# MoE tail: expert outputs stored, gathered back, added to the residual and squared as whole rows instead of three column groups

A Trainium2 kernel in raw Bass, reviewed for correctness before it was run.

## The reference

~~~python
import functools
import jax, jax.numpy as jnp
from jax import lax
import numpy as np
D_MODEL = 2048
BATCH = 1
SEQ = 256
DEPTH = 2
HEAD_DIM = 128
N_HEADS = D_MODEL // HEAD_DIM
MIX_WIDTH = N_HEADS * HEAD_DIM
N_SB_HEADS = N_HEADS // 2
N_FOX_HEADS = N_HEADS - N_SB_HEADS
SB_WIDTH = N_SB_HEADS * HEAD_DIM
FOX_WIDTH = N_FOX_HEADS * HEAD_DIM
P_IN = 3 * SB_WIDTH + 4 * FOX_WIDTH + N_FOX_HEADS
D_FF = (11 * D_MODEL) // 4
N_EXPERTS = 8
TOP_K = 2
D_FF_EXPERT = D_MODEL // 2
BLOCK_Q = 128
N_QUERY_CHUNKS = 8
NORM_EPS = 1e-6
kernel_name = "hybrid_stickbreak_fox_moe_trunk"
def rmsnorm(x, g):
    xf = x.astype(jnp.float32)
    y = xf * lax.rsqrt(jnp.mean(xf * xf, axis=-1, keepdims=True) + NORM_EPS)
    return (y * g.astype(jnp.float32)).astype(x.dtype)
def head_rmsnorm(o, g):
    b, s, w = o.shape
    h = w // HEAD_DIM
    return rmsnorm(o.reshape(b, s, h, HEAD_DIM), g.reshape(h, HEAD_DIM)).reshape(b, s, w)
def split_heads(t):
    b, s, w = t.shape
    return t.reshape(b, s, w // HEAD_DIM, HEAD_DIM)
def to_query_blocks(t):
    b, s, h, d = t.shape
    return t.reshape(b, s // BLOCK_Q, BLOCK_Q, h, d).transpose(1, 0, 3, 2, 4)
def from_query_blocks(o):
    nb, b, h, q, d = o.shape
    return o.transpose(1, 0, 3, 2, 4).reshape(b, nb * q, h * d)
def causal_sweep(block_fn, per_block, s_len):
    nb = s_len // BLOCK_Q
    starts = jnp.arange(nb, dtype=jnp.int32) * BLOCK_Q
    n_chunks = min(N_QUERY_CHUNKS, nb)
    outs = []
    for c in range(n_chunks):
        b0 = (c * nb) // n_chunks
        b1 = ((c + 1) * nb) // n_chunks
        xs = tuple(a[b0:b1] for a in per_block) + (starts[b0:b1],)
        outs.append(lax.map(functools.partial(block_fn, key_len=b1 * BLOCK_Q), xs))
    return jnp.concatenate(outs, axis=0)
def stick_breaking_attention(q, k, v):
    s_len = q.shape[1]
    kh = k.transpose(0, 2, 1, 3)
    vh = v.transpose(0, 2, 1, 3)
    scale = HEAD_DIM ** -0.5
    r = jnp.arange(BLOCK_Q)
    tri_incl = (r[:, None] >= r[None, :]).astype(jnp.float32)
    def block(args, key_len):
        q_blk, t0 = args
        nk = key_len // BLOCK_Q
        kk = kh[:, :, :key_len]
        vv = vh[:, :, :key_len]
        z = jnp.einsum('bhqd,bhkd->bhqk', q_blk, kk,
                       preferred_element_type=jnp.float32) * scale
        q_pos = t0 + jnp.arange(BLOCK_Q)
        mask = jnp.arange(key_len)[None, :] < q_pos[:, None]
        sp = jnp.where(mask, jax.nn.softplus(z), 0.0)
        b, h, nq, _ = sp.shape
        sp_b = sp.reshape(b, h, nq, nk, BLOCK_Q)
        within = jnp.einsum('bhqnj,js->bhqns', sp_b, tri_incl)
        nb_idx = jnp.arange(nk)
        strict = (nb_idx[:, None] > nb_idx[None, :]).astype(jnp.float32)
        after = jnp.einsum('bhqn,nm->bhqm', jnp.sum(sp_b, axis=-1), strict)
        rev = (within + after[..., None]).reshape(b, h, nq, key_len)
        w = jnp.exp(jnp.where(mask, z - rev, -jnp.inf))
        return jnp.einsum('bhqk,bhkd->bhqd', w.astype(vv.dtype), vv)
    out = causal_sweep(block, (to_query_blocks(q),), s_len)
    return from_query_blocks(out)
def forgetting_attention(q, k, v, log_f):
    b, s_len, h, _ = q.shape
    nb = s_len // BLOCK_Q
    kh = k.transpose(0, 2, 1, 3)
    vh = v.transpose(0, 2, 1, 3)
    c = lax.cumsum(log_f, axis=1).transpose(0, 2, 1)
    c_blocks = c.reshape(b, h, nb, BLOCK_Q).transpose(2, 0, 1, 3)
    scale = HEAD_DIM ** -0.5
    def block(args, key_len):
        q_blk, c_q, t0 = args
        kk = kh[:, :, :key_len]
        vv = vh[:, :, :key_len]
        logits = jnp.einsum('bhqd,bhkd->bhqk', q_blk, kk,
                            preferred_element_type=jnp.float32) * scale
        logits = logits + c_q[..., :, None] - c[:, :, None, :key_len]
        q_pos = t0 + jnp.arange(BLOCK_Q)
        mask = jnp.arange(key_len)[None, :] <= q_pos[:, None]
        p = jax.nn.softmax(jnp.where(mask, logits, -jnp.inf), axis=-1)
        return jnp.einsum('bhqk,bhkd->bhqd', p.astype(vv.dtype), vv)
    out = causal_sweep(block, (to_query_blocks(q), c_blocks), s_len)
    return from_query_blocks(out)
def hybrid_mixer(a, w_in, b_forget, q_norm, k_norm, sb_out_norm, fox_out_norm, w_out):
    proj = a @ w_in
    offs = [SB_WIDTH, 2 * SB_WIDTH, 3 * SB_WIDTH,
            3 * SB_WIDTH + FOX_WIDTH, 3 * SB_WIDTH + 2 * FOX_WIDTH,
            3 * SB_WIDTH + 3 * FOX_WIDTH, 3 * SB_WIDTH + 4 * FOX_WIDTH]
    sb_q, sb_k, sb_v, fx_q, fx_k, fx_v, fx_g, fx_f = jnp.split(proj, offs, axis=-1)
    sb_o = stick_breaking_attention(split_heads(sb_q), split_heads(sb_k), split_heads(sb_v))
    sb_o = head_rmsnorm(sb_o, sb_out_norm)
    fq = rmsnorm(split_heads(fx_q), q_norm)
    fk = rmsnorm(split_heads(fx_k), k_norm)
    log_f = jax.nn.log_sigmoid((fx_f + b_forget).astype(jnp.float32))
    fox_o = forgetting_attention(fq, fk, split_heads(fx_v), log_f)
    fox_o = head_rmsnorm(fox_o, fox_out_norm) * jax.nn.sigmoid(fx_g)
    return jnp.concatenate([sb_o, fox_o], axis=-1) @ w_out
def swiglu(h, wg, wu, wd):
    return (jax.nn.silu(h @ wg) * (h @ wu)) @ wd
def moe_swiglu(h, router_w, wg, wu, wd):
    b, s, d = h.shape
    tokens = h.reshape(b * s, d)
    probs = jax.nn.softmax((tokens @ router_w).astype(jnp.float32), axis=-1)
    top_p, top_i = lax.top_k(probs, TOP_K)
    top_p = top_p / jnp.sum(top_p, axis=-1, keepdims=True)
    gates = jnp.sum(jax.nn.one_hot(top_i, N_EXPERTS, dtype=jnp.float32) * top_p[..., None],
                    axis=1).astype(tokens.dtype)
    y = jnp.zeros_like(tokens)
    for e in range(N_EXPERTS):
        y = y + gates[:, e:e + 1] * swiglu(tokens, wg[e], wu[e], wd[e])
    return y.reshape(b, s, d)
def setup_inputs(seed: int = 0) -> dict:
    key = jax.random.key(seed)
    ks = jax.random.split(key, 20)
    n_dense = (DEPTH + 1) // 2
    n_moe = DEPTH // 2
    nrm = jax.random.normal
    f32 = jnp.float32
    def gain(k, shape):
        return 1.0 + 0.02 * nrm(k, shape, f32)
    return {
        "x": nrm(ks[0], (BATCH, SEQ, D_MODEL), f32),
        "attn_norm": gain(ks[1], (DEPTH, D_MODEL)),
        "w_in": nrm(ks[2], (DEPTH, D_MODEL, P_IN), f32) * D_MODEL ** -0.5,
        "b_forget": 0.1 * nrm(ks[3], (DEPTH, N_FOX_HEADS), f32),
        "fox_q_norm": gain(ks[4], (DEPTH, HEAD_DIM)),
        "fox_k_norm": gain(ks[5], (DEPTH, HEAD_DIM)),
        "sb_out_norm": gain(ks[6], (DEPTH, SB_WIDTH)),
        "fox_out_norm": gain(ks[7], (DEPTH, FOX_WIDTH)),
        "w_out": nrm(ks[8], (DEPTH, MIX_WIDTH, D_MODEL), f32) * MIX_WIDTH ** -0.5,
        "ffn_norm": gain(ks[9], (DEPTH, D_MODEL)),
        "dense_w_gate": nrm(ks[10], (n_dense, D_MODEL, D_FF), f32) * D_MODEL ** -0.5,
        "dense_w_up": nrm(ks[11], (n_dense, D_MODEL, D_FF), f32) * D_MODEL ** -0.5,
        "dense_w_down": nrm(ks[12], (n_dense, D_FF, D_MODEL), f32) * D_FF ** -0.5,
        "router_w": nrm(ks[13], (n_moe, D_MODEL, N_EXPERTS), f32) * D_MODEL ** -0.5,
        "moe_w_gate": nrm(ks[14], (n_moe, N_EXPERTS, D_MODEL, D_FF_EXPERT), f32) * D_MODEL ** -0.5,
        "moe_w_up": nrm(ks[15], (n_moe, N_EXPERTS, D_MODEL, D_FF_EXPERT), f32) * D_MODEL ** -0.5,
        "moe_w_down": nrm(ks[16], (n_moe, N_EXPERTS, D_FF_EXPERT, D_MODEL), f32) * D_FF_EXPERT ** -0.5,
        "final_norm": gain(ks[17], (D_MODEL,)),
    }
def reference(x, attn_norm, w_in, b_forget, fox_q_norm, fox_k_norm, sb_out_norm,
              fox_out_norm, w_out, ffn_norm, dense_w_gate, dense_w_up, dense_w_down,
              router_w, moe_w_gate, moe_w_up, moe_w_down, final_norm):
    h = x
    for layer in range(DEPTH):
        a = rmsnorm(h, attn_norm[layer])
        h = h + hybrid_mixer(a, w_in[layer], b_forget[layer], fox_q_norm[layer],
                             fox_k_norm[layer], sb_out_norm[layer], fox_out_norm[layer],
                             w_out[layer])
        m = rmsnorm(h, ffn_norm[layer])
        i = layer // 2
        if layer % 2 == 0:
            h = h + swiglu(m, dense_w_gate[i], dense_w_up[i], dense_w_down[i])
        else:
            h = h + moe_swiglu(m, router_w[i], moe_w_gate[i], moe_w_up[i], moe_w_down[i])
    return rmsnorm(h, final_norm)
_drawn_inputs = setup_inputs
def setup_inputs(seed=0):
    import zlib
    import numpy as np
    out = dict(_drawn_inputs(seed))
    spreads = {}
    factors = {'fox_q_norm': 7.249, 'fox_k_norm': 4.584, 'fox_out_norm': 2.913, 'final_norm': 2.826}
    for name, (base, spread) in spreads.items():
        noise = np.random.default_rng([zlib.crc32(name.encode()), seed]).standard_normal(out[name].shape)
        drawn = base * np.exp(spread * noise) if base else spread * noise
        out[name] = __import__('jax').numpy.asarray(drawn.astype(out[name].dtype))
    for name, factor in factors.items():
        out[name] = (out[name] * factor).astype(out[name].dtype)
    return out
~~~

## The kernel before

This version passed the check below.

Parts that the change does not touch are left out, as marked.

~~~python
from contextlib import ExitStack
import concourse.bass as bass
from concourse import mybir
F32 = mybir.dt.float32
F32R = mybir.dt.float32r
U32 = mybir.dt.uint32
ALU = mybir.AluOpType
ACT = mybir.ActivationFunctionType
AX = mybir.AxisListType
P = 128
COLS = 512
BLOCKS = 2
UNIT_CHUNKS = 2
TILE_UNITS = 2
RAW_SLOTS = 4
SPLIT_SLOTS = 4
POOL_UNIT = 3
LEAD = 3
QUAD = 4
QUAD_PAIRS = 2
NEG = -1e30
EPS = 1e-6
# ... lines 23 to 37 left out
def trunk(nc, x, attn_norm, w_in, b_forget, fox_q_norm, fox_k_norm, sb_out_norm, fox_out_norm, w_out,
          ffn_norm, dense_w_gate, dense_w_up, dense_w_down, router_w, moe_w_gate, moe_w_up, moe_w_down,
          final_norm, out):
    D = x.shape[2]
    DEPTH = w_in.shape[0]
    CH = D // P
    HEADS = sb_out_norm.shape[1] // P
    W = sb_out_norm.shape[1]
    EXPERTS = router_w.shape[2]
    F_EXP = moe_w_gate.shape[3]
    SCALE = float(P) ** -0.5
    assert x.shape[1] == BLOCKS * P and DEPTH == 2 and CH == 16 and HEADS == 8 and EXPERTS == 8
    NCOL = D // COLS
    GC = COLS // P
    JOB_UNITS = CH // UNIT_CHUNKS
# ... lines 53 to 57 left out
    NJ = len(jobs)
    PROJ_UNITS = NJ * JOB_UNITS
    out_units = [(c, u) for c in range(NCOL) for u in range(JOB_UNITS - 2)]
    out_units += [(c, u) for c in range(NCOL) for u in (JOB_UNITS - 2, JOB_UNITS - 1)]
    OUT_FIRST, OUT_LAST = (0, JOB_UNITS - 2), (JOB_UNITS - 3, JOB_UNITS - 1)
    ATT_UNITS = PROJ_UNITS + len(out_units)
    F_AT = 2 * JOB_UNITS
    DECAY_OUT, BIAS_IN = 5, {7: 2, 13: 3}
    quad_start = [(1 + max(j for j in range(NJ) if jobs[j][0] == q)) * JOB_UNITS for q in range(4)]
    PAIR_STEPS = {"scores": (2, 11), "second": (5, 14), "values": (6, 17), "turn": (9, 20)}
# ... lines 68 to 73 left out
    GROUPS = [dense_w_gate.shape[2] // COLS, EXPERTS * F_EXP // COLS]
    UP_UNITS, DOWN_UNITS = JOB_UNITS, GC // UNIT_CHUNKS
    GROUP_UNITS = 2 * UP_UNITS + NCOL * DOWN_UNITS
    TURN_AT = UP_UNITS + 1
    ffn_start = [ATT_UNITS, 2 * ATT_UNITS + GROUPS[0] * GROUP_UNITS]
    layer_start = [0, ATT_UNITS + GROUPS[0] * GROUP_UNITS]
    HALVES = F_EXP // COLS
# ... lines 81 to 84 left out
    PASS_UNITS = DOWN0 + len(down_units)
    PASS_TILES = PASS_UNITS // TILE_UNITS
# ... lines 87 to 90 left out
    MAX_PASSES = EXPERTS + (2 * BLOCKS * P - EXPERTS) // P
    TABLE = 16
    OWN_DVE_PASS = 5
    E_MAX = 1e19
    assert MAX_PASSES < TABLE and M0 % 8 == 0 and PASS_UNITS % 8 == 0
    groups_before = [0, GROUPS[0]]
    ATT_USES = (NJ + 2 * NCOL) // 2
    att_uses = [0, ATT_USES + 3 * GROUPS[0]]
    ffn_uses = [u + ATT_USES for u in att_uses]
    TURN_AT_END = {-6: 0, -4: 1, -2: 2}
    SPLIT_AT_END = {-5: 0, -3: 1, -1: 2}
    SQUARE_AT_END = {-4: 0, -2: 1}
    ROWS_AT_END = {-6: 0, -4: 1, -2: 2}
    SQUARE_FIRST, SQUARED_FIRST = {2: 0, 4: 1}, 5
    SILU_STEPS = 2 + BLOCKS
    OWN_DVE_GROUP = SILU_STEPS
    silu_at = {2 * UP_UNITS - 1: 0, 2 * UP_UNITS: 1, 2 * UP_UNITS + 2: 2, 2 * UP_UNITS + 4: 3}
    gexp = [0, 2 + GROUPS[0]]
    with ExitStack() as ctx:
        def sb(name, shape, dt=F32):
            return ctx.enter_context(nc.sbuf_tensor(name, shape, dt))
        def sem(name):
            return ctx.enter_context(nc.semaphore(name))
# ... lines 114 to 122 left out
        PW = 3 * P
# ... lines 124 to 146 left out
        NG_ATT, NG_FFN, NG_HEAD, NG_QK = 0, 2 * CH, 4 * CH, 4 * CH + 4 * HEADS
        NROWS = NG_QK + 4
# ... lines 149 to 176 left out
        slot_nrr, slot_gate = rt[:, 94:95], rt[:, 95:96]
        tv = sb("tv", [P, 2, 2, 3])
        slot_token = sb("slot_token", [P, 1], U32)
        home = sb("home", [P, 4], U32)
        hits = ob[:].rearrange("p a n -> p (a n)")[:, 0:TABLE * EXPERTS].rearrange("p (t e) -> p t e", t=TABLE)
        table_f = sb("table_f", [P, TABLE])
        table = sb("table", [P, TABLE + 1], mybir.dt.int32)
        flat = lambda t: t[:].rearrange("p c n -> p (c n)")
        x_hi, x_lo = (flat(t)[:, 0:D].rearrange("p (c n) -> p c n", c=CH) for t in (a_hi, a_lo))
        hT_h, hT_l = (flat(t)[:, D:D + F_EXP].rearrange("p (c n) -> p c n", n=P) for t in (a_hi, a_lo))
        y_out = nat[:, 0:2].rearrange("p a b n -> p (a b n)")
        x_rows = scr
        back = [flat(t).bitcast(F32).rearrange("p (b j n) -> p b j n", b=BLOCKS, j=2) for t in (o_hi, o_lo)]
        back = [back[0], back[1][:, :, :, 0:COLS], back[1][:, :, :, COLS:2 * COLS]]
        fin = [t[:].rearrange("p h n -> p (h n)") for t in (qT, kT)]
        gain_row = nat[:, 0:2].rearrange("p a b n -> p (a b n)")
        n_rows = [nat[:, 2], nat[:, 3]] + [t.rearrange("p (b n) -> p b n", b=BLOCKS) for t in fin]
        ncT = sb("ncT", [HEADS, BLOCKS * P])
        decay_dram = nc.dram_tensor("decay_dram", [DEPTH, HEADS, BLOCKS * P], F32)
        tokens_dram = nc.dram_tensor("tokens_dram", [BLOCKS * P, D], F32)
        Y_COLS = (slice(0, 2 * COLS), slice(2 * COLS, 3 * COLS), slice(3 * COLS, D))
        slots_dram = [nc.dram_tensor(f"slots_dram{n}", [MAX_PASSES * P, c.stop - c.start], F32)
                      for n, c in enumerate(Y_COLS)]
        acc = ctx.enter_context(nc.psum_tensor("acc", [P, 2, BLOCKS, COLS], F32))
        X = ctx.enter_context(nc.psum_tensor("X", [P, 4, COLS], F32))
        accs = acc[:].rearrange("p a b n -> p (a b) n")
        loaded = [sem(f"loaded{s}") for s in range(RAW_SLOTS)]
        hi_ready = sem("hi_ready")
        lo_ready = sem("lo_ready")
        pool_ready = sem("pool_ready")
        used = sem("used")
        free = [sem(f"free{s}") for s in range(2)]
        x_in = [sem(f"x_in{c}") for c in range(NCOL)]
        small_in = sem("small_in")
        fin_in = sem("fin_in")
# ... lines 212 to 265 left out
        oT_ready = sem("oT_ready")
        rt_ps = sem("rt_ps")
        rt_copied = sem("rt_copied")
        rtT_ps = sem("rtT_ps")
        rt_max = sem("rt_max")
        rt_exp = sem("rt_exp")
        chosen = sem("chosen")
        ranks_ps = sem("ranks_ps")
        table_ready = sem("table_ready")
        row_in = sem("row_in")
        n_ready = sem("n_ready")
        rows_out = sem("rows_out")
        last_out = sem("last_out")
        spare_in = sem("spare_in")
        transfer_may = sem("transfer_may")
        pick_ready = sem("pick_ready")
        gates_ready = sem("gates_ready")
        slots_ps = sem("slots_ps")
        gathered = sem("gathered")
        returned = [sem(f"returned{n}") for n in range(3)]
        h_added = sem("h_added")
        turned_ps = sem("turned_ps")
        turned_hi = sem("turned_hi")
        turned_lo = sem("turned_lo")
        slot_ready = sem("slot_ready")
        hT_ps = sem("hT_ps")
        hT_hi = sem("hT_hi")
        hT_ready = sem("hT_ready")
        act_own = sem("act_own")
        dve_own = sem("dve_own")
        pool_own = sem("pool_own")
        def pools(u):
# ... lines 298 to 307 left out
        def h_ready(eng, n, c):
# ... lines 309 to 312 left out
            else:
                eng.wait_ge(free[c % 2], ffn_uses[n // 2] - 1 + c // 2)
        block = ctx.enter_context(nc.Block())
        N_SMALL = 4 + 2 + DEPTH
        @block.sync
        def _(sp_):
# ... lines 319 to 332 left out
            for layer in range(DEPTH):
                tile = layer_start[layer] // TILE_UNITS
                for j, (_, _, col) in enumerate(jobs):
                    if layer == 0 and j == 0:
                        load(0, w_in[0, 0:COLS, col:col + COLS])
                        load_x(1)
                        sp_.wait_ge(small_in, 16 * N_SMALL)
                        for t in range(1, CH // GC):
                            load(t, w_in[0, t * COLS:(t + 1) * COLS, col:col + COLS])
                            if t + 1 < NCOL:
                                load_x(t + 1)
                        for l in range(DEPTH):
                            sp_.dma_start(thin[:, l], w_in[l].rearrange("(c p) n -> p c n", p=P)[:, :, 3 * W + 4 * W:])\
                               .then_inc(thin_in, 16)
                        sp_.dma_start(thin[:, 2], router_w[0].rearrange("(c p) n -> p c n", p=P)).then_inc(thin_in, 16)
                        continue
                    if j == DECAY_OUT:
                        sp_.wait_ge(decay_ready, layer + 1)
                        sp_.dma_start(decay_dram[layer], ncT[:]).then_inc(decay_out, 16)
                    if j in BIAS_IN:
                        quad = BIAS_IN[j]
                        n = 2 * layer + quad - 2
                        sp_.wait_ge(decay_out, 16 * (layer + 1))
                        if n:
                            sp_.wait_ge(m_ready, 2 * n)
                        rows_ = decay_dram[layer:layer + 1, QUAD * (quad - 2):QUAD * (quad - 1), :]
                        sp_.dma_start(fx_bias[:, :, 0:P], rows_[:, :, 0:P].broadcast_to([P, QUAD, P])).then_inc(bias_in, 16)
                        sp_.dma_start(fx_bias[:, :, P:PW], rows_.broadcast_to([P, QUAD, BLOCKS * P])).then_inc(bias_in, 16)
                    load_wide(tile + j * CH // GC, w_in[layer], slice(col, col + COLS))
                for n, (c, u) in enumerate(out_units):
                    if layer == DEPTH - 1 and n == len(out_units) // 2:
                        sp_.wait_ge(qkT_ps, 4 * DEPTH)
                        sp_.dma_start(gain_row, ffn_norm[1:2, :].broadcast_to([P, D])).then_inc(row_in, 16)
                    if n % TILE_UNITS == 0:
                        r = u * UNIT_CHUNKS * P
# ... lines 368 to 386 left out
                else:
                    wg, wu, wd = moe_w_gate[0], moe_w_up[0], moe_w_down[0]
                    load_wide(tile, wg[0], slice(0, COLS))
                    tile += CH // GC
                    sp_.wait_ge(rows_out, 16 * NCOL)
                    for half, t in enumerate(fin):
                        sp_.dma_start(t, final_norm.rearrange("(a n) -> a n", a=1)[:, half * (D // 2):(half + 1) * (D // 2)]
                                      .broadcast_to([P, D // 2])).then_inc(fin_in, 16)
                    sp_.wait_ge(table_ready, 1)
                    passes = sp_.value_load(table[0:1, TABLE:TABLE + 1], min_val=EXPERTS, max_val=MAX_PASSES)
                    def after_gate(e, i):
# ... lines 398 to 409 left out
                                t += 1
                        return t
                    with sp_.Fori(0, passes - 1) as i:
                        e = sp_.value_load(table[0:1, bass.ds(i, 1)], min_val=0, max_val=EXPERTS - 1)
                        t = after_gate(e, i)
                        e = sp_.value_load(table[0:1, bass.ds(i + 1, 1)], min_val=0, max_val=EXPERTS - 1)
                        load_wide(t, wg[e], slice(0, COLS), PASS_TILES, i)
                    t = after_gate(e, passes - 1)
                    for n in range((LEAD + TILE_UNITS - 1) // TILE_UNITS):
                        low_ready(sp_, TILE_UNITS * (t + n - RAW_SLOTS) + TILE_UNITS - 1, PASS_UNITS, passes - 1)
                        sp_.dma_start(raw[:, (t + n) % RAW_SLOTS, 0, 0, 0:8], wd[0][0:P, 0:8])\
                           .then_inc(loaded[(t + n) % RAW_SLOTS], 16)
            sp_.wait_ge(free[1], passes * 4 + ffn_uses[1])
            sp_.dma_start(slots_dram[2][bass.ds((passes - 1) * P, P), :], y_out[:, 3 * COLS:D]).then_inc(last_out, 16)
            for b in range(BLOCKS):
                for n, half in enumerate((slice(0, D // 2), slice(D // 2, D))):
                    sp_.wait_ge(r_ready, 1 + 2 * b + n)
                    sp_.dma_start(out[0, b * P:(b + 1) * P, half], h[:, b, half]).then_inc(stored, 16)
            sp_.wait_ge(stored, 16 * 2 * BLOCKS)
        @block.gpsimd
        def _(pool):
            pool.memset(ident[:], 0.0).then_inc(pool_own, 1)
            pool.memset(ones[:], 1.0).then_inc(pool_own, 1)
            pool.memset(sb_off[:], 0.0).then_inc(pool_own, 1)
            pool.memset(fx_neg[:], 0.0).then_inc(pool_own, 1)
            pool.memset(epsc[:], EPS).then_inc(pool_own, 1)
# ... lines 436 to 444 left out
                                   fill=-1.0, base=0, pattern=[[1, P]], channel_multiplier=-1).then_inc(consts, 1)
                pool.affine_select(out=fx_neg[:, at:at + P], in_=fx_neg[:, at:at + P], compare_op=ALU.is_ge,
                                   fill=NEG, base=0, pattern=[[-1, P]], channel_multiplier=1).then_inc(consts, 1)
            def low_parts(u, per, i):
                pool.wait_ge(hi_ready, lin(u + 1, per, i))
                low_ready(pool, u - 1, per, i)
                nc.gpsimd.tensor_tensor(w_lo[:, u % SPLIT_SLOTS],
                                        raw[:, (u // TILE_UNITS) % RAW_SLOTS, u % TILE_UNITS],
                                        w_hi[:, u % SPLIT_SLOTS].bitcast(F32), ALU.subtract).then_inc(pool_ready, 1)
            with pool.Fori(0, M0 // 8) as i:
                low_parts(POOL_UNIT, 8, i)
                low_parts(4 + POOL_UNIT, 8, i)
            for n, cols in enumerate(Y_COLS):
                spare = slice(EXPERTS * P, MAX_PASSES * P)
                pool.dma_start(slots_dram[n][spare, :], moe_w_down[0, 0][0:(MAX_PASSES - EXPERTS) * P, cols])\
                    .then_inc(spare_in, 16)
            pool.wait_ge(w_ready, 8 * DEPTH)
            pool.wait_ge(spare_in, 48)
            nc.gpsimd.iota(count, pattern=[[1, P]], base=0, channel_multiplier=0,
                           allow_small_or_imprecise_dtypes=True).then_inc(pool_own, 1)
            nc.gpsimd.iota(token, pattern=[[P, BLOCKS]], base=0, channel_multiplier=1,
                           allow_small_or_imprecise_dtypes=True).then_inc(pool_own, 1)
            for q in range(NCOL):
                pool.wait_ge(n_ready, q + 1)
                pool.dma_start(tokens_dram[:, q * COLS:(q + 1) * COLS].rearrange("(b p) n -> p b n", p=P), n_rows[q])\
                    .then_inc(rows_out, 16)
            def gather_rows(n, per=0, i=None):
                pool.wait_ge(slot_ready, lin(n + 1, per, i))
                if i is None:
                    pool.wait_ge(rows_out, 16 * NCOL)
                else:
                    pool.wait_ge(turned_ps, lin(4 * n, 4 * per, i))
                    pool.sem_inc(transfer_may, 1)
                pool.indirect_dma_start(x_rows[:], None, tokens_dram[:], bass.IndirectOffsetOnAxis(slot_token[:, 0:1], 0))\
                    .then_inc(gathered, 16)
            def y_done(jobs_, i):
                for s in range(2):
                    pool.wait_ge(free[s], lin(ffn_uses[1] + jobs_[s], 4, i))
                pool.sem_inc(transfer_may, 1)
            def store_y(n, i, done):
                pool.dma_start(slots_dram[n][bass.ds(i * P, P), :], y_out[:, Y_COLS[n]]).then_inc(done, 16)
            gather_rows(0)
            pool.wait_ge(table_ready, 1)
            passes = pool.value_load(table[0:1, TABLE:TABLE + 1], min_val=EXPERTS, max_val=MAX_PASSES)
            with pool.Fori(0, passes - 1) as i:
                gather_rows(1, 1, i)
                y_done((3, 3), i)
                store_y(0, i, rows_out)
                y_done((4, 3), i)
                store_y(1, i, rows_out)
                y_done((4, 4), i)
                store_y(2, i, rows_out)
            last = passes - 1
            def return_rows(n):
                for b in range(BLOCKS):
                    for j in range(2):
                        pool.indirect_dma_start(back[n][:, b, j], None, slots_dram[n][:],
                                                bass.IndirectOffsetOnAxis(home[:, 2 * j + b:2 * j + b + 1], 0))\
                            .then_inc(returned[n], 16)
            gather_rows(1, 1, last)
            y_done((3, 3), last)
            store_y(0, last, rows_out)
            y_done((4, 3), last)
            store_y(1, last, rows_out)
            pool.wait_ge(rows_out, last * 48 + 16 * (NCOL + 2))
            pool.sem_inc(transfer_may, 1)
            return_rows(0)
            return_rows(1)
            pool.wait_ge(last_out, 16)
            return_rows(2)
        N_CONSTS = 7
        @block.scalar
        def _(act):
            own = Own()
            def split_hi(u, per=0, i=None):
                slot = u % SPLIT_SLOTS
                tile = u // TILE_UNITS
                if u % TILE_UNITS == 0:
                    act.wait_ge(loaded[tile % RAW_SLOTS],
                                lin(16 * (tile // RAW_SLOTS + 1), 16 * per // (TILE_UNITS * RAW_SLOTS), i))
                if i is not None or u >= SPLIT_SLOTS:
                    act.wait_ge(used, lin(u - SPLIT_SLOTS + 1, per, i))
                nc.scalar.activation(w_hi[:, slot], raw[:, tile % RAW_SLOTS, u % TILE_UNITS], ACT.Copy)\
                  .then_inc(hi_ready, 1)
            def rsqrt_guess(y, s, n, scale, signal):
                nc.scalar.activation(y, s, ACT.Ln, bias=epsc[:, 0:1], scale=scale).then_inc(act_own, 1)
                act.wait_ge(act_own, own.up())
                nc.scalar.activation(y, y, ACT.Exp, scale=-0.5).then_inc(signal, 1)
            def by_token(dst, src, func, scale, signal):
# ... lines 534 to 550 left out
            def square_cols(n, c):
                h_ready(act, n, c)
                if squared[0]:
                    act.wait_ge(sq_cols, squared[0])
                squared[0] += 1
                for b in range(BLOCKS):
                    ins = nc.scalar.activation(eg[:, b], h[:, b, c * COLS:(c + 1) * COLS], ACT.Square,
                                               accum_out=sums[:, b, c:c + 1])
                ins.then_inc(sq_cols, 1)
            def norm_guess(n):
                act.wait_ge(ss_sum, n)
                rsqrt_guess(rr, ss, 2, 1.0 / D, ss_ready)
            def input_hi(n, quarter):
# ... lines 564 to 578 left out
            for layer in range(DEPTH):
                L = layer
# ... lines 581 to 587 left out
                for u in range(ATT_UNITS):
# ... lines 589 to 594 left out
                    if layer == 0 and u in SQUARE_FIRST:
# ... lines 596 to 599 left out
                        else:
                            act.wait_ge(act_own, own.n)
                        nc.scalar.activation(scr[:, 0:D], h[:, b, :], ACT.Square, accum_out=ss[:, b:b + 1])\
                          .then_inc(act_own, 1)
                        own.up()
                        if b == BLOCKS - 1:
                            act.wait_ge(act_own, own.n)
                            rsqrt_guess(rr, ss, 2, 1.0 / D, ss_ready)
                    if layer == 0 and u == JOB_UNITS - 2:
                        act.wait_ge(thin_in, 16 * (DEPTH + 1))
                        nc.scalar.activation(thin_hi[:], thin, ACT.Copy).then_inc(thin_h, 1)
                    if u == F_AT + 1:
                        act.wait_ge(f_x, L + 1)
                        nc.scalar.activation(fl, fz, ACT.Abs).then_inc(act_own, 1)
                        act.wait_ge(act_own, own.up())
                        nc.scalar.activation(fl, fl, ACT.Exp, scale=-1.0).then_inc(act_own, 1)
                        act.wait_ge(act_own, own.up())
                        nc.scalar.activation(fl, fl, ACT.Ln, bias=1.0).then_inc(f_ln, 1)
                    if j < NJ and last:
# ... lines 619 to 642 left out
                    for name, q, p in steps.get(u, ()):
# ... lines 644 to 649 left out
                        elif name == "scores" and not fx:
                            zp = X[:, 0:2, 0:PW]
                            act.wait_ge(z_ps, np_ + 1)
                            nc.scalar.activation(zs, zp, ACT.Copy, scale=SCALE).then_inc(z_scaled, 1)
                            nc.scalar.activation(t1, zp, ACT.Abs, scale=SCALE).then_inc(act_own, 1)
                            act.wait_ge(act_own, own.up())
                            nc.scalar.activation(t1, t1, ACT.Exp, scale=-1.0).then_inc(act_own, 1)
                            act.wait_ge(act_own, own.up())
                            nc.scalar.activation(t1, t1, ACT.Ln, bias=1.0).then_inc(z_ln, 1)
                        elif name == "scores":
# ... lines 660 to 729 left out
            with act.Fori(0, passes) as i:
                for u in range(PASS_UNITS):
                    split_hi(M0 + u + LEAD, PASS_UNITS, i)
                    if u < DOWN0 and u % (2 * UP_UNITS) == UP_UNITS - 1:
                        half = u // (2 * UP_UNITS)
                        act.wait_ge(used, lin(M0 + u + 1, PASS_UNITS, i))
                        act.wait_ge(slot_ready, i + 1)
                        act.wait_ge(free[0], lin(ffn_uses[1] - 2 + 3 * half, 4, i))
                        nc.scalar.activation(eg[:, 0], accs[:, 2 * half], ACT.Exp, scale=slot_nrr).then_inc(g_exp, 1)
                    if u < DOWN0 and u % (2 * UP_UNITS) == UP_UNITS + 1:
# ... lines 740 to 742 left out
                    if u < DOWN0 and u % (2 * UP_UNITS) == UP_UNITS + 2:
                        half = u // (2 * UP_UNITS)
                        act.wait_ge(e_ln, lin(half + 1, HALVES, i))
                        nc.scalar.activation(eg[:, 1], eg[:, 1], ACT.Exp, scale=-1.0).then_inc(guess_ready, 1)
                    if u in turn_at:
                        act.wait_ge(hT_ps, lin(GROUPS[0] + turn_at[u] + 1, HALVES, i))
                        nc.scalar.activation(hT_h[:, turn_at[u] * GC:turn_at[u] * GC + GC].rearrange("p c n -> p (c n)"),
                                             X[:, 0], ACT.Copy).then_inc(hT_hi, 1)
                    if u in down_end:
                        c = down_end[u]
                        act.wait_ge(used, lin(M0 + u + 1, PASS_UNITS, i))
                        if c == 0:
                            act.wait_ge(rows_out, lin(16 * NCOL, 48, i))
                        nc.scalar.activation(y_out[:, c * COLS:(c + 1) * COLS], accs[:, c], ACT.Copy)\
                          .then_inc(free[c % 2], 1)
                    if u in turn_x_at:
                        turned_high(4 + turn_x_at[u], 4, i)
            for n, cols in enumerate(Y_COLS):
                act.wait_ge(h_added, n + 1)
                if n:
                    act.wait_ge(sq_cols, NCOL * 3 + n)
                for b in range(BLOCKS):
                    junk = X[:, 2 * b:2 * b + 2].rearrange("p a n -> p (a n)")[:, 0:cols.stop - cols.start]
                    ins = nc.scalar.activation(junk, h[:, b, cols], ACT.Square, accum_out=sums[:, b, n:n + 1])
                ins.then_inc(sq_cols, 1)
            norm_guess(4)
        @block.vector
        def _(dve):
            own = Own()
            def split_lo(u, per=0, i=None):
                if pools(u):
                    return
                slot = u % SPLIT_SLOTS
                dve.wait_ge(hi_ready, lin(u + 1, per, i))
                nc.vector.tensor_tensor(w_lo[:, slot], raw[:, (u // TILE_UNITS) % RAW_SLOTS, u % TILE_UNITS],
                                        w_hi[:, slot].bitcast(F32), ALU.subtract).then_inc(lo_ready, 1)
            def refine(y, s, x_, t_, scale, guessed, value):
                nc.vector.tensor_scalar(x_, s, scale, EPS, ALU.mult, ALU.add).then_inc(dve_own, 1)
                own.up()
                dve.wait_ge(guessed, value)
# ... lines 783 to 785 left out
                dve.wait_ge(dve_own, own.up())
                nc.vector.tensor_scalar(t_, t_, -0.5, 1.5, ALU.mult, ALU.add).then_inc(dve_own, 1)
                dve.wait_ge(dve_own, own.up())
                nc.vector.tensor_tensor(y, y, t_, ALU.mult).then_inc(dve_own, 1)
                dve.wait_ge(dve_own, own.up())
            def input_lo(n, quarter):
                for k in range(4 * quarter, 4 * quarter + 4):
                    g = (NG_ATT if n % 2 == 0 else NG_FFN) + (n // 2) * CH + k
                    bank = 2 * (quarter % 2) + (k % 4) // 2
                    dve.wait_ge(a_hi_ready, CH * n + k // 2 * 2 + 2)
                    nc.vector.scalar_tensor_tensor(
                        out=a_lo[:, k, :], in0=X[:, bank, (k % 2) * 256:(k % 2) * 256 + 256],
                        scalar=gain[:, g:g + 1], in1=a_hi[:, k, :].bitcast(F32), op0=ALU.mult,
                        op1=ALU.subtract).then_inc(a_ready, 1)
            def at_end(n, u):
                if u in SPLIT_AT_END:
                    input_lo(n, SPLIT_AT_END[u])
            def one_over_rms(n):
                if n:
                    dve.wait_ge(sq_cols, NCOL * n if n < 4 else NCOL * 3 + len(Y_COLS))
                    nc.vector.reduce_sum(ss, sums if n < 4 else sums[:, :, 0:3], AX.X).then_inc(ss_sum, 1)
                    dve.wait_ge(ss_sum, n)
                else:
                    dve.wait_ge(ss_ready, 1)
                refine(rr, ss, xx, tt, 1.0 / D, ss_ready, n + 1)
                for b in range(BLOCKS):
                    nc.vector.tensor_scalar(rr8[:, b], ones[:, 0:HEADS], rr[:, b:b + 1], None, ALU.mult)
                nc.vector.tensor_scalar(nrr, rr, -1.0, None, ALU.mult).then_inc(rr_ready, 1)
            def at_start(n, u):
                if u == 1:
                    input_lo(n, 3)
                if u == (2 if n else SQUARED_FIRST):
                    one_over_rms(n)
            def wide(ap, n):
                return ap.rearrange("p (n o) -> p n o", o=1).broadcast_to([P, n, P])
            def add_to_h(c, s, end):
                dve.wait_ge(used, end)
                nc.vector.tensor_tensor(h[:, :, c * COLS:(c + 1) * COLS], h[:, :, c * COLS:(c + 1) * COLS],
                                        acc[:, s], ALU.add).then_inc(free[s], 1)
            def gained(q):
                if q == 0:
                    dve.wait_ge(row_in, 16)
                dve.wait_ge(free[q % 2], ffn_uses[1] - 1 + q // 2)
                cols = slice(q * COLS, (q + 1) * COLS)
                nc.vector.tensor_tensor(n_rows[q], h[:, :, cols], gain_row[:, cols].rearrange("p (o n) -> p o n", o=1)
                                        .broadcast_to([P, BLOCKS, COLS]), ALU.mult).then_inc(n_ready, 1)
            for layer in range(DEPTH):
                L = layer
# ... lines 834 to 843 left out
                for u in range(ATT_UNITS):
# ... lines 845 to 852 left out
                    if u == F_AT:
# ... lines 854 to 859 left out
                        nc.vector.tensor_scalar(fz, fl, bf[:, L:L + 1], None, ALU.add)
                        nc.vector.tensor_scalar(fm, fl, bf[:, L:L + 1], 0.0, ALU.add, ALU.min).then_inc(f_x, 1)
                    if u == F_AT + 2:
                        dve.wait_ge(f_ln, L + 1)
                        nc.vector.tensor_tensor_scan(fc, fm, fl, 0.0, ALU.add, ALU.subtract).then_inc(f_log, 1)
                        dve.wait_ge(f_log, L + 1)
                        if L:
# ... lines 867 to 872 left out
                    if j < NJ and last:
# ... lines 874 to 885 left out
                        if what == "g":
                            dve.wait_ge(g_exp, gexp[L] + quad - 1)
                            nc.vector.tensor_scalar(g_nat, eg[:], 1.0, None, ALU.add).then_inc(free[j % 2], 1)
                    if 0 < j <= NJ and 0 <= u % JOB_UNITS - 2 < BLOCKS and jobs[j - 1][1] == "g":
                        dve.wait_ge(free[(j - 1) % 2], att_uses[layer] + (j - 1) // 2 + 1)
# ... lines 891 to 900 left out
                    for name, q, p in steps.get(u, ()):
# ... lines 902 to 919 left out
                        elif name == "scores" and not fx:
                            dve.wait_ge(z_scaled, 4 * L + 2 * q + p + 1)
                            dve.wait_ge(z_ln, 4 * L + 2 * q + p + 1)
                            nc.vector.scalar_tensor_tensor(out=sp[:], in0=zs, scalar=0.0, in1=t1, op0=ALU.max,
                                                           op1=ALU.add).then_inc(dve_own, 1)
                            dve.wait_ge(dve_own, own.up())
                            for a in range(2):
# ... lines 927 to 1089 left out
            dve.wait_ge(rt_exp, 1)
            nc.vector.tensor_tensor(gt1[:, :, 0:1], eq[:, :, 0:1], eq[:, :, 1:2], ALU.add).then_inc(dve_own, 1)
            dve.wait_ge(dve_own, own.up())
            nc.vector.reciprocal(gt1[:, :, 1:2], gt1[:, :, 0:1]).then_inc(dve_own, 1)
# ... lines 1094 to 1105 left out
            dve.wait_ge(dve_own, own.up())
            nc.vector.tensor_tensor_scan(last_pass, n_pass, off_e, 0.0, ALU.add, ALU.add).then_inc(dve_own, 1)
            dve.wait_ge(dve_own, own.up())
            nc.vector.tensor_tensor(off_e, last_pass, n_pass, ALU.subtract).then_inc(dve_own, 1)
            dve.wait_ge(dve_own, own.up())
            nc.vector.tensor_scalar(off_e, off_e, float(P), -1.0, ALU.mult, ALU.add).then_inc(dve_own, 1)
            dve.wait_ge(dve_own, own.up())
            for b in range(BLOCKS):
# ... lines 1114 to 1119 left out
            nc.vector.reduce_sum(pos[:, 0:2], first, AX.X)
            nc.vector.reduce_sum(pos[:, 2:4], second, AX.X).then_inc(dve_own, 1)
            own.up()
            def make_pick():
# ... lines 1124 to 1128 left out
            def next_slots(n, per=0, i=None):
                dve.wait_ge(pick_ready, lin(n + 1, per, i))
                nc.vector.tensor_scalar(pos, pos, -float(P), None, ALU.add).then_inc(dve_own, 1)
            def read_slots(n, per=0, i=None):
                dve.wait_ge(slots_ps, lin(n + 1, per, i))
                if i is not None:
                    dve.wait_ge(gathered, lin(16 * n, 16 * per, i))
                    dve.wait_ge(free[1], lin(ffn_uses[1] + HALVES, 4, i))
                nc.vector.tensor_copy(rt[:, 94:96], X[:, 1, 1:3])
                nc.vector.tensor_copy(slot_token[:], X[:, 1, 0:1]).then_inc(slot_ready, 1)
# ... lines 1139 to 1145 left out
            make_pick()
            nc.vector.tensor_copy(home[:], pos).then_inc(dve_own, 1)
            dve.wait_ge(dve_own, own.up())
            next_slots(0)
# ... lines 1150 to 1153 left out
            dve.wait_ge(dve_own, own.up())
            nc.vector.reduce_sum(table_f[:], hits, AX.X).then_inc(dve_own, 1)
            dve.wait_ge(dve_own, own.up())
            nc.vector.tensor_scalar(table[:, 0:TABLE], table_f[:], float(EXPERTS - 1), None, ALU.min)
# ... lines 1158 to 1163 left out
            with dve.Fori(0, passes) as i:
                own.enter(i, OWN_DVE_PASS)
                for u in range(PASS_UNITS):
# ... lines 1167 to 1171 left out
                    if u < DOWN0 and step in (4, 5):
                        if step == 4:
                            dve.wait_ge(guess_ready, lin(half + 1, HALVES, i))
                            nc.vector.scalar_tensor_tensor(out=eg[:, 0], in0=eg[:, 0], scalar=1.0, in1=eg[:, 1],
                                                           op0=ALU.add, op1=ALU.mult).then_inc(dve_own, 1)
                        else:
                            dve.wait_ge(dve_own, own.now())
# ... lines 1179 to 1184 left out
                    if u < DOWN0 and u % (2 * UP_UNITS) == 2 * UP_UNITS - 1:
                        half = u // (2 * UP_UNITS)
                        dve.wait_ge(used, lin(M0 + u + 1, PASS_UNITS, i))
                        dve.wait_ge(free[0], lin(ffn_uses[1] + half + 1, 4, i))
                        dve.wait_ge(slot_ready, i + 1)
                        nc.vector.scalar_tensor_tensor(out=hid1, in0=accs[:, 2 * half + 1], scalar=slot_gate, in1=silu1,
# ... lines 1191 to 1196 left out
                                                ALU.subtract).then_inc(hT_ready, 1)
                    if u == 2 * UP_UNITS + 4:
                        dve.wait_ge(dve_own, own.now())
                        make_pick()
                    if u == 2 * UP_UNITS + 5:
                        next_slots(1, 1, i)
                        own.up()
                    if u == slots_read:
                        read_slots(1, 1, i)
                    if u in turn_x_at:
                        turned_low(4 + turn_x_at[u], 4, i)
                own.leave(passes)
            for n, cols in enumerate(Y_COLS):
                dve.wait_ge(returned[n], 64)
                for j in range(2):
                    if j:
                        dve.wait_ge(dve_own, own.up())
                    ins = nc.vector.tensor_tensor(h[:, :, cols], h[:, :, cols], back[n][:, :, j], ALU.add)
                    ins.then_inc(dve_own if j == 0 else h_added, 1)
            one_over_rms(4)
            dve.wait_ge(fin_in, 32)
            for b in range(BLOCKS):
                for half in (slice(0, D // 2), slice(D // 2, D)):
                    nc.vector.scalar_tensor_tensor(out=h[:, b, half], in0=h[:, b, half], scalar=rr[:, b:b + 1],
                                                   in1=fin[half.start // (D // 2)], op0=ALU.mult, op1=ALU.mult).then_inc(r_ready, 1)
        @block.tensor
        def _(pe):
            def products(lhs_hi, lhs_lo, k0, s, first, last, u, per=0, i=None):
                slot = u % SPLIT_SLOTS
                low_ready(pe, u, per, i)
                for c in range(UNIT_CHUNKS):
# ... lines 1228 to 1263 left out
            for layer in range(DEPTH):
                L = layer
# ... lines 1266 to 1501 left out
_INS = ["x", "attn_norm", "w_in", "b_forget", "fox_q_norm", "fox_k_norm", "sb_out_norm", "fox_out_norm", "w_out",
        "ffn_norm", "dense_w_gate", "dense_w_up", "dense_w_down", "router_w", "moe_w_gate", "moe_w_up",
        "moe_w_down", "final_norm"]
def kernel(**inputs):
# ... lines 1506 to 1511 left out
    for name in _INS:
        a = _np.ascontiguousarray(inputs[name])
        arrays[f"in_{name}"] = a
        args.append(nc.dram_tensor(f"in_{name}", a.shape, _mybir.dt.from_np(a.dtype), kind="ExternalInput").ap())
    shape = arrays["in_x"].shape
    args.append(nc.dram_tensor("out_0", shape, _mybir.dt.float32, kind="ExternalOutput").ap())
# ... lines 1518 to 1521 left out
~~~

## The change

Each expert pass now stores its 128 finished rows to one `slots_dram` tensor in a single full-width DMA, instead of three column-group DMAs into three tensors. After the last pass, Pool gathers whole rows back per token block and per choice, with one semaphore for each gather. Vector adds them to `h` block by block, and Scalar squares each full row straight into `ss`. This removes the separate last store on the SP queue and the final reduction over partial sums.

~~~diff
--- before.py
+++ after.py
@@ -185,19 +185,16 @@
         x_hi, x_lo = (flat(t)[:, 0:D].rearrange("p (c n) -> p c n", c=CH) for t in (a_hi, a_lo))
         hT_h, hT_l = (flat(t)[:, D:D + F_EXP].rearrange("p (c n) -> p c n", n=P) for t in (a_hi, a_lo))
         y_out = nat[:, 0:2].rearrange("p a b n -> p (a b n)")
         x_rows = scr
-        back = [flat(t).bitcast(F32).rearrange("p (b j n) -> p b j n", b=BLOCKS, j=2) for t in (o_hi, o_lo)]
-        back = [back[0], back[1][:, :, :, 0:COLS], back[1][:, :, :, COLS:2 * COLS]]
+        back = [flat(t).bitcast(F32).rearrange("p (j n) -> p j n", j=2) for t in (o_hi, o_lo)]
         fin = [t[:].rearrange("p h n -> p (h n)") for t in (qT, kT)]
         gain_row = nat[:, 0:2].rearrange("p a b n -> p (a b n)")
         n_rows = [nat[:, 2], nat[:, 3]] + [t.rearrange("p (b n) -> p b n", b=BLOCKS) for t in fin]
         ncT = sb("ncT", [HEADS, BLOCKS * P])
         decay_dram = nc.dram_tensor("decay_dram", [DEPTH, HEADS, BLOCKS * P], F32)
         tokens_dram = nc.dram_tensor("tokens_dram", [BLOCKS * P, D], F32)
-        Y_COLS = (slice(0, 2 * COLS), slice(2 * COLS, 3 * COLS), slice(3 * COLS, D))
-        slots_dram = [nc.dram_tensor(f"slots_dram{n}", [MAX_PASSES * P, c.stop - c.start], F32)
-                      for n, c in enumerate(Y_COLS)]
+        slots_dram = nc.dram_tensor("slots_dram", [MAX_PASSES * P, D], F32)
         acc = ctx.enter_context(nc.psum_tensor("acc", [P, 2, BLOCKS, COLS], F32))
         X = ctx.enter_context(nc.psum_tensor("X", [P, 4, COLS], F32))
         accs = acc[:].rearrange("p a b n -> p (a b) n")
         loaded = [sem(f"loaded{s}") for s in range(RAW_SLOTS)]
@@ -274,16 +271,15 @@
         table_ready = sem("table_ready")
         row_in = sem("row_in")
         n_ready = sem("n_ready")
         rows_out = sem("rows_out")
-        last_out = sem("last_out")
         spare_in = sem("spare_in")
         transfer_may = sem("transfer_may")
         pick_ready = sem("pick_ready")
         gates_ready = sem("gates_ready")
         slots_ps = sem("slots_ps")
         gathered = sem("gathered")
-        returned = [sem(f"returned{n}") for n in range(3)]
+        returned = [[sem(f"returned{b}_{j}") for j in range(2)] for b in range(BLOCKS)]
         h_added = sem("h_added")
         turned_ps = sem("turned_ps")
         turned_hi = sem("turned_hi")
         turned_lo = sem("turned_lo")
@@ -418,10 +414,8 @@
                     for n in range((LEAD + TILE_UNITS - 1) // TILE_UNITS):
                         low_ready(sp_, TILE_UNITS * (t + n - RAW_SLOTS) + TILE_UNITS - 1, PASS_UNITS, passes - 1)
                         sp_.dma_start(raw[:, (t + n) % RAW_SLOTS, 0, 0, 0:8], wd[0][0:P, 0:8])\
                            .then_inc(loaded[(t + n) % RAW_SLOTS], 16)
-            sp_.wait_ge(free[1], passes * 4 + ffn_uses[1])
-            sp_.dma_start(slots_dram[2][bass.ds((passes - 1) * P, P), :], y_out[:, 3 * COLS:D]).then_inc(last_out, 16)
             for b in range(BLOCKS):
                 for n, half in enumerate((slice(0, D // 2), slice(D // 2, D))):
                     sp_.wait_ge(r_ready, 1 + 2 * b + n)
                     sp_.dma_start(out[0, b * P:(b + 1) * P, half], h[:, b, half]).then_inc(stored, 16)
@@ -453,14 +447,12 @@
                                         w_hi[:, u % SPLIT_SLOTS].bitcast(F32), ALU.subtract).then_inc(pool_ready, 1)
             with pool.Fori(0, M0 // 8) as i:
                 low_parts(POOL_UNIT, 8, i)
                 low_parts(4 + POOL_UNIT, 8, i)
-            for n, cols in enumerate(Y_COLS):
-                spare = slice(EXPERTS * P, MAX_PASSES * P)
-                pool.dma_start(slots_dram[n][spare, :], moe_w_down[0, 0][0:(MAX_PASSES - EXPERTS) * P, cols])\
-                    .then_inc(spare_in, 16)
+            spare = slice(EXPERTS * P, MAX_PASSES * P)
+            pool.dma_start(slots_dram[spare, :], moe_w_down[0, 0][0:(MAX_PASSES - EXPERTS) * P, :]).then_inc(spare_in, 16)
             pool.wait_ge(w_ready, 8 * DEPTH)
-            pool.wait_ge(spare_in, 48)
+            pool.wait_ge(spare_in, 16)
             nc.gpsimd.iota(count, pattern=[[1, P]], base=0, channel_multiplier=0,
                            allow_small_or_imprecise_dtypes=True).then_inc(pool_own, 1)
             nc.gpsimd.iota(token, pattern=[[P, BLOCKS]], base=0, channel_multiplier=1,
                            allow_small_or_imprecise_dtypes=True).then_inc(pool_own, 1)
@@ -476,43 +468,29 @@
                     pool.wait_ge(turned_ps, lin(4 * n, 4 * per, i))
                     pool.sem_inc(transfer_may, 1)
                 pool.indirect_dma_start(x_rows[:], None, tokens_dram[:], bass.IndirectOffsetOnAxis(slot_token[:, 0:1], 0))\
                     .then_inc(gathered, 16)
-            def y_done(jobs_, i):
+            def store_y(i):
                 for s in range(2):
-                    pool.wait_ge(free[s], lin(ffn_uses[1] + jobs_[s], 4, i))
+                    pool.wait_ge(free[s], lin(ffn_uses[1] + 4, 4, i))
                 pool.sem_inc(transfer_may, 1)
-            def store_y(n, i, done):
-                pool.dma_start(slots_dram[n][bass.ds(i * P, P), :], y_out[:, Y_COLS[n]]).then_inc(done, 16)
+                pool.dma_start(slots_dram[bass.ds(i * P, P), :], y_out).then_inc(rows_out, 16)
             gather_rows(0)
             pool.wait_ge(table_ready, 1)
             passes = pool.value_load(table[0:1, TABLE:TABLE + 1], min_val=EXPERTS, max_val=MAX_PASSES)
             with pool.Fori(0, passes - 1) as i:
                 gather_rows(1, 1, i)
-                y_done((3, 3), i)
-                store_y(0, i, rows_out)
-                y_done((4, 3), i)
-                store_y(1, i, rows_out)
-                y_done((4, 4), i)
-                store_y(2, i, rows_out)
+                store_y(i)
             last = passes - 1
-            def return_rows(n):
-                for b in range(BLOCKS):
-                    for j in range(2):
-                        pool.indirect_dma_start(back[n][:, b, j], None, slots_dram[n][:],
-                                                bass.IndirectOffsetOnAxis(home[:, 2 * j + b:2 * j + b + 1], 0))\
-                            .then_inc(returned[n], 16)
             gather_rows(1, 1, last)
-            y_done((3, 3), last)
-            store_y(0, last, rows_out)
-            y_done((4, 3), last)
-            store_y(1, last, rows_out)
-            pool.wait_ge(rows_out, last * 48 + 16 * (NCOL + 2))
+            store_y(last)
+            pool.wait_ge(rows_out, last * 16 + 16 * (NCOL + 1))
             pool.sem_inc(transfer_may, 1)
-            return_rows(0)
-            return_rows(1)
-            pool.wait_ge(last_out, 16)
-            return_rows(2)
+            for b in range(BLOCKS):
+                for j in range(2):
+                    pool.indirect_dma_start(back[b][:, j], None, slots_dram[:],
+                                            bass.IndirectOffsetOnAxis(home[:, 2 * j + b:2 * j + b + 1], 0))\
+                        .then_inc(returned[b][j], 16)
         N_CONSTS = 7
         @block.scalar
         def _(act):
             own = Own()
@@ -751,22 +729,25 @@
                     if u in down_end:
                         c = down_end[u]
                         act.wait_ge(used, lin(M0 + u + 1, PASS_UNITS, i))
                         if c == 0:
-                            act.wait_ge(rows_out, lin(16 * NCOL, 48, i))
+                            act.wait_ge(rows_out, lin(16 * NCOL, 16, i))
                         nc.scalar.activation(y_out[:, c * COLS:(c + 1) * COLS], accs[:, c], ACT.Copy)\
                           .then_inc(free[c % 2], 1)
                     if u in turn_x_at:
                         turned_high(4 + turn_x_at[u], 4, i)
-            for n, cols in enumerate(Y_COLS):
-                act.wait_ge(h_added, n + 1)
-                if n:
-                    act.wait_ge(sq_cols, NCOL * 3 + n)
-                for b in range(BLOCKS):
-                    junk = X[:, 2 * b:2 * b + 2].rearrange("p a n -> p (a n)")[:, 0:cols.stop - cols.start]
-                    ins = nc.scalar.activation(junk, h[:, b, cols], ACT.Square, accum_out=sums[:, b, n:n + 1])
-                ins.then_inc(sq_cols, 1)
-            norm_guess(4)
+            for b in range(BLOCKS):
+                act.wait_ge(h_added, b + 1)
+                if b:
+                    act.wait_ge(act_own, own.n)
+                ins = nc.scalar.activation(X[:].rearrange("p a n -> p (a n)"), h[:, b, :], ACT.Square,
+                                           accum_out=ss[:, b:b + 1])
+                if b == 0:
+                    ins.then_inc(act_own, 1)
+                    own.up()
+            ins.then_inc(sq_cols, 1)
+            act.wait_ge(sq_cols, NCOL * 3 + 1)
+            rsqrt_guess(rr, ss, 2, 1.0 / D, ss_ready)
         @block.vector
         def _(dve):
             own = Own()
             def split_lo(u, per=0, i=None):
@@ -800,11 +781,13 @@
             def at_end(n, u):
                 if u in SPLIT_AT_END:
                     input_lo(n, SPLIT_AT_END[u])
             def one_over_rms(n):
-                if n:
-                    dve.wait_ge(sq_cols, NCOL * n if n < 4 else NCOL * 3 + len(Y_COLS))
-                    nc.vector.reduce_sum(ss, sums if n < 4 else sums[:, :, 0:3], AX.X).then_inc(ss_sum, 1)
+                if n == 4:
+                    dve.wait_ge(sq_cols, NCOL * 3 + 1)
+                elif n:
+                    dve.wait_ge(sq_cols, NCOL * n)
+                    nc.vector.reduce_sum(ss, sums, AX.X).then_inc(ss_sum, 1)
                     dve.wait_ge(ss_sum, n)
                 else:
                     dve.wait_ge(ss_ready, 1)
                 refine(rr, ss, xx, tt, 1.0 / D, ss_ready, n + 1)
@@ -1205,15 +1188,15 @@
                         read_slots(1, 1, i)
                     if u in turn_x_at:
                         turned_low(4 + turn_x_at[u], 4, i)
                 own.leave(passes)
-            for n, cols in enumerate(Y_COLS):
-                dve.wait_ge(returned[n], 64)
+            for b in range(BLOCKS):
                 for j in range(2):
+                    dve.wait_ge(returned[b][j], 16)
                     if j:
                         dve.wait_ge(dve_own, own.up())
-                    ins = nc.vector.tensor_tensor(h[:, :, cols], h[:, :, cols], back[n][:, :, j], ALU.add)
-                    ins.then_inc(dve_own if j == 0 else h_added, 1)
+                    nc.vector.tensor_tensor(h[:, b, :], h[:, b, :], back[b][:, j], ALU.add)\
+                      .then_inc(dve_own if j == 0 else h_added, 1)
             one_over_rms(4)
             dve.wait_ge(fin_in, 32)
             for b in range(BLOCKS):
                 for half in (slice(0, D // 2), slice(D // 2, D)):
~~~

## The check

The check is the build for the chip, then a run in the instruction-level simulator with its race detector on. The run must end, and the outputs must be finite and agree with the reference within bounds. The ways it can end:

A. it passes
B. a data race: two accesses to the same memory (SBUF, PSUM or DRAM) that nothing orders, a PSUM bank conflict among them
C. a semaphore race: a wait that different increments can meet, or an increment or clear that is not ordered with a wait and can change what the wait sees
D. deadlock or hang: instructions wait on each other for ever, whether the build finds the cycle, the simulator stops, or the run times out
E. NaN or inf turns up in an output or on the way
F. wrong values: finite, but they differ from the reference by more than the check allows
G. a read of memory that was never written or still holds another tile's data, or an access out of bounds
H. the build refuses the kernel: no space, an operand or instruction that the hardware rules do not allow, or a check of the builder such as low-precision accumulation
I. the chip stops the program with an error

## The review, before the run

**Counts on `rows_out`.** The token stores give 16·NCOL = 64, and `gather_rows(0)` waits for them. Each pass then adds 16.
- Scalar's `act.wait_ge(rows_out, lin(16 * NCOL, 16, i))` asks for 64+16i before pass i overwrites `y_out`, so the stores of passes 0..i-1 have landed.
- Pool's last wait is `last * 16 + 16 * (NCOL + 1)` = 64+16(last+1), which is every store. At most one store is in flight, since store i+1 needs copies that Scalar makes only after store i completes.

**`y_out` read by the store.** Each `free[s]` gains four counts a pass: two from the halves and two from the y copies. `store_y` waits both at `ffn_uses[1] + 4 + 4i`, the condition of the old `y_done((4, 4), i)`. The next pass cannot supply a missing count. Its half-0 release on Vector follows Scalar's gate Exp, and that Exp follows the y copies in Scalar's order.

**`transfer_may`.** It now gets fewer increments per pass. No visible line waits on it; it appears only after register-valued waits and before a Pool DMA. `store_y` and the final return both keep that shape.

**`slots_dram`.** It has 11·128 = 1408 rows.
- Passes 0–7 always write rows 0–1023. The spare DMA fills 1024–1407 from 384 of the 1024 rows of `moe_w_down[0, 0]`.
- It is one DMA, so `wait_ge(spare_in, 16)` is exact and precedes any store.
- The last store ends at row 10·128+128 = 1408, in bounds.

**Return buffers.** `o_hi` and `o_lo` each hold 4096 fp32 per partition, so `"p (j n) -> p j n"` gives n = 2048 and a `[128, 2048]` target. The existing gather into `x_rows` already moves 8 KiB rows. The index `2 * j + b` matches `pos[:, 0:2]` for first choices and `pos[:, 2:4]` for second. The gathers start later than before, so older uses of these buffers are no closer.

**Vector adds.** Each gather has its own semaphore, waited at 16. The j=0 add raises `dve_own`, and j=1 waits `own.up()` before reading `h` again. `h_added` ends at 2, matching Scalar's `b + 1`.

**Scalar squares.** This is the newest synchronisation.
- Block 0 writes all four banks of `X` after `h_added` ≥ 1. That increment follows every Vector read of `X`. The old code covered the same four banks after the same wait.
- Block 1 overwrites `X` only after `act_own` ≥ `own.n`, with `own.up()` called once for the one increment.
- `ins.then_inc(sq_cols, 1)` takes the count from 12 to 13. Both waits use `NCOL * 3 + 1` = 13.
- Vector's wait for 13 also covers block 0's `ss` column, because Scalar waited on `act_own` before block 1.

**`ss` and `rr` reuse.** Vector's earlier reads in `one_over_rms(3)` precede its `h_added` increments, which Scalar waits on. `ss_ready` reaches 5 through the direct `rsqrt_guess`, and `refine` waits for n+1 = 5. Dropping `ss_sum` at n = 4 leaves no waiter behind.

**Final scaling.** Vector writes `h` only after `sq_cols` = 13, so both squares have read it. SP still waits on `r_ready` 1..4.

**Build.** The semaphore total is unchanged: `last_out` and three `returned` go, four come. A 2048-element ScalarE write across four PSUM banks is wider than the two-bank writes before. It is below the 4K PSUM free size that the Trainium skill's "ScalarE: Activation LUTs" page gives. `accum_out=ss[:, b:b+1]` on a full row is already used in layer 0.

**Numerics.** The additions to `h` keep their order. One 2048-term sum replaces three partial sums, and layer 0 already sums that way.

**Least trust.** The Scalar tail deserves it: `own.n` after the loops, and the four-bank junk write. The old tail called `rsqrt_guess` with `own.up()` at the same point, so the count was already right there.

Chances: A 0.91, B 0.03, C 0.01, D 0.015, E 0.005, F 0.01, G 0.005, H 0.01, I 0.005.

Forecast: A

## The result

The version passed the check. It also gave the right result on a Trainium2 chip.

## An earlier try

An earlier version of this change deadlocked:

~~~text
DeadlockException: Deadlock detected!
simulate(): machine quiescent with 8 timeline(s) still parked — deadlock:
  core 0 I-10952: parked on DeviceAcquire { device: Engine { engine: Activation, component: WAIT_STAGE }, role: OTHER, parts: DeviceParts { mask: 65535, mode: 0 } }
  core 0 I-10958: parked on SemWait { wait: SyncWait { sync_type: semaphore, id: 97, ant_name: Some("barrier_Pool_Activation_PE_DVE_SP_release"), wait_mode: sem_ge_imm, wait_value: Some(1), wait_reg: None }, receive_overhead_ns: 12 }
  core 0 I-10964: parked on SemWait { wait: SyncWait { sync_type: semaphore, id: 96, ant_name: Some("barrier_Pool_Activation_PE_DVE_SP_gather"), wait_mode: sem_ge_imm, wait_value: Some(4), wait_reg: None }, receive_overhead_ns: 8 }
  core 0 I-2852: parked on SemWait { wait: SyncWait { sync_type: semaphore, id: 124, ant_name: Some("ss_sum"), wait_mode: sem_ge_imm, wait_value: Some(4), wait_reg: None }, receive_overhead_ns: 8 }
  core 0 I-2854: parked on DeviceAcquire { device: Engine { engine: Activation, component: WAIT_STAGE }, role: OTHER, parts: DeviceParts { mask: 65535, mode: 0 } }
[cut]
~~~

From that version to this one:

~~~diff
--- before.py
+++ after.py
@@ -739,19 +739,20 @@
                 act.wait_ge(h_added, b + 1)
                 if b:
                     act.wait_ge(act_own, own.n)
                 ins = nc.scalar.activation(X[:].rearrange("p a n -> p (a n)"), h[:, b, :], ACT.Square,
                                            accum_out=ss[:, b:b + 1])
                 if b == 0:
                     ins.then_inc(act_own, 1)
                     own.up()
             ins.then_inc(sq_cols, 1)
-            norm_guess(4)
+            act.wait_ge(sq_cols, NCOL * 3 + 1)
+            rsqrt_guess(rr, ss, 2, 1.0 / D, ss_ready)
         @block.vector
         def _(dve):
             own = Own()
             def split_lo(u, per=0, i=None):
                 if pools(u):
                     return
                 slot = u % SPLIT_SLOTS
                 dve.wait_ge(hi_ready, lin(u + 1, per, i))
                 nc.vector.tensor_tensor(w_lo[:, slot], raw[:, (u // TILE_UNITS) % RAW_SLOTS, u % TILE_UNITS],
~~~

## Why

**The tail handshake.** In the code order of the passing version, Scalar squares both blocks into `ss`. It then raises `sq_cols`, waits on that count, and calls `rsqrt_guess(rr, ss, 2, 1.0 / D, ss_ready)`. Vector finishes its adds and enters `one_over_rms(4)`. There it waits for `NCOL * 3 + 1` = 13 on `sq_cols`, and inside `refine` waits for 5 on `ss_ready`.

`sq_cols` stands at 12 after the three earlier norms, so the single new increment makes 13. `ss_ready` gets one increment from the first norm, three from `norm_guess(1..3)` and one from the direct call, which makes 5.

**The earlier try decides this place.** Its only difference was `norm_guess(4)` at the end of Scalar's code.
- Scalar, in code order: the squares, the `sq_cols` increment, `act.wait_ge(ss_sum, n)` with n = 4, and only then the instructions that raise `ss_ready`.
- Vector, in code order: the adds, the `sq_cols` wait, then `refine` and its wait on `ss_ready`. The new `if n == 4:` branch has no `reduce_sum`, so it raises no `ss_sum`.

`ss_sum` was therefore raised for n = 1, 2 and 3 only. Scalar waited for a fourth count that no instruction gave, and Vector waited for Scalar's guess behind it. The tool shows the first wait: `ant_name: Some("ss_sum")` with `wait_value: Some(4)`. Only `norm_guess(4)` can ask for that value, because Vector's own `ss_sum` wait is skipped at n = 4. Vector's wait does not appear by name in the printed part of the list.

The repair also needs its new wait. `rsqrt_guess` reads `ss`, which Scalar's own accumulator has just written, and `act.wait_ge(sq_cols, NCOL * 3 + 1)` orders the two. A version with neither wait was not run.

**Counts on `rows_out`.** The token stores give 64 and each pass gives 16. Scalar's `lin(16 * NCOL, 16, i)` lets pass i write `y_out` once the i earlier stores have landed. With the old step of 48, trip i = 1 would ask for 112 while at most 80 could arrive. Store 1 itself waits for the copies behind that wait, so the kernel would stop (not run). Pool's last wait, `last * 16 + 16 * (NCOL + 1)`, covers all `last + 1` stores before any row is gathered back.

**Spare rows.** One DMA fills rows 1024 to 1407 and gives 16, which `pool.wait_ge(spare_in, 16)` takes before any store. Keeping 48 would hang Pool (not run).

**Gathers back.** Four gathers can be in flight, and Vector now consumes them one by one. Each has its own `returned[b][j]`, so a count of 16 means that one gather has landed. The Trainium skill's "DMA: Bandwidth & Descriptors" page warns that two transfers in flight on one semaphore can fill each other's count. One semaphore per block, waited at 16 and then 32, would have that weakness (not run). The old code shared one semaphore among four gathers but waited for all 64.

**`X` as junk space.** Block 0 writes all four banks after `h_added` ≥ 1, as the old tail did after the same wait. Block 1 writes the same banks only after `act.wait_ge(act_own, own.n)`, with one `own.up()` for the one increment.

**Not settled.** No run leaves out the `act_own` wait or merges the `returned` semaphores, so their need is argued from the code. The definitions of `lin` and `Own` are left out, and so are the calls of `square_cols` and `norm_guess` before the tail. No error margin is printed.

## On a chip

The simulator pass alone would leave open whether other engine and DMA timings on silicon keep the same order. A right result on a Trainium2 chip is reported; nothing shown says how many runs were made or how the timing varied.

## The review in hindsight

The forecast was right. The deciding step was the count of the tail handshake: "`ss_ready` reaches 5 through the direct `rsqrt_guess`, and `refine` waits for n+1 = 5. Dropping `ss_sum` at n = 4 leaves no waiter behind." The earlier try shows that this was a place where the change could fail, since that version did leave a waiter behind.

The weak point is the ranking within the Scalar tail, which the review rightly trusted least. It named `own.n` after the loops and the four-bank write there, and closed the removed `ss_sum` increment in one sentence. It did not list the waits on `ss_sum`, which are `norm_guess` on Scalar and the `elif n:` branch on Vector, to show that neither is reached with n = 4. That listing would have made the closing argument visible.

The check of `own` is also loosely argued. It says the old tail's count "was already right there", but the new tail adds one more `own.up()`. The count holds because that call is paired with one increment, as the review states earlier.

## What to carry to other kernels

When a change removes the instruction that raises a semaphore, list every wait on that semaphore, those inside shared helpers included, and check the highest value each one asks for. Here a helper on another engine still asked for a fourth `ss_sum`, and the kernel deadlocked. When transfers in flight together are consumed one by one, give each its own semaphore, because a shared count does not say which transfer has landed.
